# Transformer block with attention, gated linear attention and product-key expert layer

A Trainium2 kernel in Tile, and a series of changes to it. Each change is traced through the code, then its result is given.

The kernel runs 512 tokens of width 1024 through modulated norms, attention and gated linear attention mixers, a product-key expert layer and a final norm. For token blocks 0 to 2 the expert layer is dense: TensorE accumulates gated expert outputs chunk by chunk in six PSUM tiles `acc`, with operands split into high and low parts. Block 3 (`GB`) instead fetches expert rows by indirect DMA and VectorE dots and sums them into `gacc`; the last 48 dense tokens take their hidden values from gathered rows dotted with `xs0` and `xs1`. Routing, gate building and these dots are pieces of the generator `work`, during which `manual_schedule` keeps VectorE and GpSimd in code order while the other engines may be reordered; later it covers TensorE, ScalarE and the sync queue too. Tiles share slots by tag, each slot passing on when all accesses to the earlier tile are done.

## The inputs

The reference program's inputs, by name, type and shape:

~~~text
x: float32 [1, 512, 1024]
c: float32 [1, 1024]
w_ada: float32 [1, 1024, 6144]
b_ada: float32 [1, 6144]
norm1_w: float32 [1, 1024]
w_in: float32 [1, 1024, 2320]
attn_sinks: float32 [1, 8]
gla_gate_up: float32 [1, 16, 256]
gla_gate_bias: float32 [1, 256]
gla_norm_w: float32 [1, 128]
w_out: float32 [1, 1024, 1024]
norm2_w: float32 [1, 1024]
peer_wq: float32 [1, 1024, 2048]
peer_subkeys: float32 [1, 8, 2, 128, 128]
peer_u: float32 [1, 16384, 1024]
peer_v: float32 [1, 16384, 1024]
final_norm_w: float32 [1024]
~~~

## The kernel

This version passes the check below. Parts that the changes do not touch are left out, as marked.

~~~python
from contextlib import ExitStack, nullcontext
import concourse.bass as bass
import concourse.tile as tile
from concourse import mybir
from concourse._compat import with_exitstack
F32 = mybir.dt.float32
FR = mybir.dt.float32r
BF = mybir.dt.bfloat16
I32 = mybir.dt.int32
U32 = mybir.dt.uint32
AF = mybir.ActivationFunctionType
OP = mybir.AluOpType
AX = mybir.AxisListType
PSUM = bass.MemoryType.PSUM
P = 128
D = 1024
KD = 8
NT = 4
T = 512
EPS = 1e-6
NEG = -1.0e30
FMIN = -3.4028234663852886e38
TAU = 16.0
NL = 7
DENSE = (0, 1, 2)
TD = 128 * len(DENSE)
GB = 3
TG = 16
NGRP = TD // TG
SETS = ((TD - 48, 32), (TD - 16, 16))
TS = sum(n for c, n in SETS)
TU = TD - TS
NGU = TU // TG
SB = DENSE[-1]
ODD_AHEAD = tuple(range(20, 32))
AHEAD = tuple(c for m in range(P // 4) for c in (4 * m, 4 * m + 2) + ((4 * m + 1, 4 * m + 3) if m in ODD_AHEAD else ()))
RING = 6
GR, G2 = 5, 4
TCARGS = dict(schedule_with_timeline_sim=True)
@with_exitstack
def peer_block_kernel(ctx: ExitStack, tc: tile.TileContext, a: dict, out: bass.AP):
    nc = tc.nc
    cp = ctx.enter_context(tc.tile_pool(name="cp", bufs=1, side="left"))
    st = ctx.enter_context(tc.tile_pool(name="st", bufs=1, side="left"))
    dr = ctx.enter_context(tc.tile_pool(name="dr", bufs=1, space=bass.MemoryType.DRAM))
    ps = ctx.enter_context(tc.tile_pool(name="ps", bufs=2, space=PSUM, side="left"))
    nc.scalar.preload_act_table_set("natural_log_exp_and_others")
    ring = {}
    def raw(shape, name):
        return st.tile(shape, F32, tag="raw", bufs=3, name=name)
    def hilo(src, shape, name, lo_eng):
        pool, bufs = ring["hl"]
        hi = pool.tile(shape, FR, tag="hi", bufs=bufs, name=name + "h")
        lo = pool.tile(shape, FR, tag="lo", bufs=bufs, name=name + "l")
        nc.scalar.activation(hi, src, AF.Copy)
        lo_eng.tensor_tensor(lo, src, hi, OP.subtract)
        return hi, lo
    def mm3(acc, lh, ll, rh, rl, start, stop):
        nc.tensor.matmul(acc, lh, rh, start=start, stop=False)
        nc.tensor.matmul(acc, lh, rl, start=False, stop=False)
        return nc.tensor.matmul(acc, ll, rh, start=False, stop=stop)
    def bcast_load(t, src, n):
        return nc.sync.dma_start(t, bass.AP(tensor=src.tensor, offset=src.offset, ap=[[0, P], [1, n]]))
    def rstd_of(pool, ss, n, w, name):
        m = pool.tile([P, w], F32, name=name + "m", tag="rsm", bufs=2)
        y = pool.tile([P, w], F32, name=name + "y", tag="rsy", bufs=2)
        t = pool.tile([P, w], F32, name=name + "t", tag="rst", bufs=2)
# ... lines 68 to 75 left out
    cT = cp.tile([P, KD], F32, name="cT")
    nc.sync.dma_start(cT, a["cT"])
    vec = cp.tile([P, 48 + 8 + 8 + 2], F32, name="vec")
    nc.sync.dma_start(vec, a["vecT"])
    badaT, n1T, n2T, gbT = vec[:, 0:48], vec[:, 48:56], vec[:, 56:64], vec[:, 64:66]
    iop = cp.tile([P, P], I32, name="iop")
    nc.gpsimd.iota(iop, pattern=[[1, P]], base=0, channel_multiplier=-1)
    ident = cp.tile([P, P], F32, name="ident")
    nc.vector.tensor_scalar(ident, iop, 0.0, None, op0=OP.is_equal)
    ion = cp.tile([P, P], F32, name="ion")
    nc.gpsimd.iota(ion, pattern=[[1, P]], base=0, channel_multiplier=0, allow_small_or_imprecise_dtypes=True)
    iob = cp.tile([P, 16], BF, name="iob")
    nc.vector.tensor_copy(iob, ion[:, :16])
    ones = cp.tile([P, P], F32, name="ones")
    nc.vector.memset(ones, 1.0)
    sink = cp.tile([P, 8], F32, name="sink")
    gnw = cp.tile([P, P], F32, name="gnw")
    modT = cp.tile([P, 48], F32, name="modT")
    aT = cp.tile([P, 2, KD], F32, name="aT")
    scs = cp.tile([P, KD], F32, name="scs")
    x1d = dr.tile([NT, P, D], F32, name="x1d")
    fps = ExitStack()
    psf = fps.enter_context(tc.tile_pool(name="psf", bufs=1, space=PSUM, side="right"))
    BUFS = {"sc": 2, "pt": 1, "po": 1, "m": 2}
    banks = {"pool": psf}
    def bank(name, tag="m"):
        return banks["pool"].tile([P, 512], F32, tag=tag, bufs=BUFS[tag], name=name)
    def bank2(name):
        return psf.tile([P, 2, 512], F32, tag="sc2", bufs=1, name=name)
    def pbank(name):
        return ps.tile([P, 512], F32, tag="ph", name=name)
    frG_s, frT_s, frA_s = ExitStack(), ExitStack(), ExitStack()
    frG = frG_s.enter_context(tc.tile_pool(name="frG", bufs=1, side="right"))
    frT = frT_s.enter_context(tc.tile_pool(name="frT", bufs=1, side="right"))
    frA = frA_s.enter_context(tc.tile_pool(name="frA", bufs=1, side="right"))
    ring["hl"] = (frA, 3)
    qT = frT.tile([P, 4, T], F32, name="qT")
    kT = frT.tile([P, T], F32, name="kT")
    vN = frT.tile([P, NT, P], F32, name="vN")
    gate1b = frG.tile([P, D], F32, name="gate1b")
    la, gq, gk = [], [], []
    for i in range(2):
        for nm, lst in (("la", la), ("gq", gq), ("gk", gk)):
            lst.append(frG.tile([P, 2, 2, P], F32, tag="blk", bufs=6, name=f"{nm}{i}"))
    gv = [frG.tile([P, 512], F32, tag="gv", bufs=NT, name=f"gv{n}") for n in range(NT)]
    Eg = frG.tile([P, NL + 2, 512], F32, tag="Eg", bufs=1, name="Eg")
    gg = [Eg[:, n, :] for n in range(NT)]
    mixA = [frG.tile([P, 4, P], F32, tag="mixA", bufs=NT + 1, name=f"mixA{n}") for n in range(NT)]
# ... lines 124 to 127 left out
    glrT = frA.tile([16, T], F32, name="glrT")
    gup = frA.tile([16, 256], F32, name="gup")
    am = frT.tile([P, 256], BF, name="am")
    nc.vector.memset(am, 0.0)
    identb = frT.tile([P, P], BF, name="identb")
# ... lines 133 to 137 left out
    LW = range(2, NL)
    lm = frG.tile([P, NL + 1, 32], BF, name="lm")
    ia = frA.tile([P, 32], I32, tag="h32", bufs=4, name="ia")
    ib = frA.tile([P, 32], I32, tag="h32", bufs=4, name="ib")
# ... lines 142 to 144 left out
    xf = frA.tile([P, 2, 32], F32, name="xf")
# ... lines 146 to 155 left out
    sm = frG.tile([P, 256], F32, name="sm")
    nc.vector.memset(sm, 1.0)
    nc.vector.memset(sm.rearrange("p (a b) -> p a b", a=2)[:, :, 0:1], 0.0)
    S = [frG.tile([P, 2, P], F32, name=f"S{j}") for j in range(2)]
    for t in S:
        nc.gpsimd.memset(t, 0.0)
    atz = [frG.tile([P, 4, P], F32, name=f"at{i}") for i in range(NT)]
    atc = [frG.tile([P, 4, 32], F32, name=f"atc{i}") for i in range(2)]
# ... lines 164 to 169 left out
    def mod_part(v, pool, tag, bufs, pb=None, dst=None):
        acc = pool.tile([P, D], F32, tag=tag, bufs=bufs, name=f"macc{v}")
# ... lines 172 to 180 left out
        if dst is not None:
            ba = pool.tile([P, D], F32, tag=tag, bufs=bufs, name=f"ba{v}")
# ... lines 183 to 195 left out
    for n in range(NT):
        sq = frA.tile([P, D], F32, tag="m4", bufs=2, name=f"sqa{n}")
        ss = frA.tile([P, 2], F32, tag="ss", bufs=2, name=f"ssa{n}")
# ... lines 199 to 205 left out
    def x_transposes(ks):
        for k in ks:
            if k % 4 == 0:
                x_transposes.two = bank2(f"xt{k}")
            pt = x_transposes.two[:, k % 4] if k % 4 < 2 else bank(f"xt{k}", ("pt", "po")[k % 2])
            for n in range(NT):
                nc.tensor.transpose(pt[:, n * P:(n + 1) * P], xn[n][k // 4][:, k % 4 * P:(k % 4 + 1) * P], ident)
            xts.append(pt)
    x_transposes(range(4))
    hTh = frA.tile([P, KD, T], FR, name="hTh")
    hTl = frA.tile([P, KD, T], FR, name="hTl")
    mtb = bank("mt")
    def mod_half(v, half):
        acc = frA.tile([P, D], F32, tag="m4", bufs=2, name=f"macc{v}{half}")[:, :512]
# ... lines 220 to 242 left out
    def fetch(src, g, w, name):
        wraw[name, g] = raw([P, KD, w], f"{name}{g}")
        nc.sync.dma_start(wraw[name, g], src)
    for half in range(2):
# ... lines 247 to 254 left out
        for k in range(4 * half, 4 * half + 4):
            h32 = frA.tile([P, T], F32, tag="h32", bufs=4, name=f"h32_{k}")
# ... lines 257 to 262 left out
    wg = frA.tile([P, KD, 16], F32, name="wg")
    nc.sync.dma_start(wg, a["w_glr"])
    wgh = frA.tile([P, KD, 16], FR, name="wgh")
    wgl = frA.tile([P, KD, 16], FR, name="wgl")
# ... lines 267 to 271 left out
    def load_group(src, g, w, name, engs):
        if (name, g) not in wraw:
            fetch(src, g, w, name)
        r = wraw.pop((name, g))
        parts = []
        for s in range(2):
            parts.append(hilo(r[:, 4 * s:4 * s + 4, :], [P, 4, w], f"{name}{g}_{s}", engs[s]))
        return lambda k: (parts[k // 4][0][:, k % 4, :], parts[k // 4][1][:, k % 4, :])
# ... lines 280 to 303 left out
    def decays():
# ... lines 305 to 308 left out
        for j in range(2):
            pz = bank(f"pz{j}", ("pt", "po")[j])
            nc.tensor.matmul(pz, gup[:, j * P:(j + 1) * P], glrT, start=True, stop=True)
            z = frA.tile([P, T], F32, tag="h32", bufs=4, name=f"z{j}")
            e = frA.tile([P, T], F32, tag="h32", bufs=4, name=f"e{j}")
# ... lines 314 to 321 left out
    def attention(n):
        W = P if n == 0 else 256
# ... lines 324 to 327 left out
        for jj in range(2):
            sS = frT.tile([P, 4, W], F32, tag="sS", bufs=2, name=f"sS{n}{jj}")
# ... lines 330 to 339 left out
            mx = frT.tile([P, 4], F32, tag="mx", bufs=2, name=f"mx{n}{jj}")
            nmx = frT.tile([P, 4], F32, tag="nmx", bufs=2, name=f"nmx{n}{jj}")
            Z = frT.tile([P, 4], F32, tag="Z", bufs=2, name=f"Z{n}{jj}")
            es = frT.tile([P, 4], F32, tag="es", bufs=2, name=f"es{n}{jj}")
# ... lines 344 to 356 left out
            for hp in range(0, 4, per):
                heads = (0, 2, 1, 3)[hp:hp + per]
                PT = frT.tile([P, per, nh, P], F32, tag="PT", bufs=2, name=f"PT{n}{jj}{hp}")
# ... lines 360 to 372 left out
    def gla_prep(i):
        flat = lambda t: t.rearrange("p n j t -> p (n j t)")
        q, k = flat(gq[i]), flat(gk[i])
        b = frG.tile([P, 512], F32, tag="b", bufs=1, name=f"b{i}")
# ... lines 377 to 379 left out
        E = Eg
# ... lines 381 to 396 left out
        kl = frG.tile([P, 512], F32, tag="kl", bufs=2, name=f"kl{i}")
        qe = frG.tile([P, 512], F32, tag="qe", bufs=2, name=f"qe{i}")
        el = frG.tile([P, 4], F32, tag="el", bufs=2, name=f"el{i}")
# ... lines 400 to 442 left out
    def gla_state(n, gated):
# ... lines 444 to 453 left out
        if n < NT - 1:
# ... lines 455 to 457 left out
            kn = frG.tile([P, 256], F32, tag="kn", bufs=1, name=f"kn{n}")
# ... lines 459 to 469 left out
        sq = frG.tile([P, P], F32, tag="gsq", bufs=1, name=f"gsq{n}")
        ss = frG.tile([P, 4], F32, tag="gss", bufs=2, name=f"gss{n}")
# ... lines 472 to 483 left out
    def gla_gate(n):
# ... lines 485 to 489 left out
        gh = frG.tile([P, 512], FR, tag="gv", bufs=NT, name=f"gh{n}")
        gl = frG.tile([P, 512], FR, tag=("kl", "qe")[n % 2], bufs=2, name=f"gl{n}")
        nc.scalar.activation(gh, pt, AF.Copy)
        nc.vector.tensor_tensor(gl, pt, gh, OP.subtract)
        al = frG.tile([P, 4, P], FR, tag="mixA", bufs=NT + 1, name=f"al{n}")
        ah = frG.tile([P, 4, P], FR, tag="blk", bufs=6, name=f"ah{n}")
# ... lines 496 to 506 left out
    vT = frA.tile([P, T], F32, tag="h32", bufs=4, name="vT")
# ... lines 508 to 541 left out
    frW = frW_s.enter_context(tc.tile_pool(name="frW", bufs=1, side="right", reuse_waits="tile"))
    h2p = ctx.enter_context(tc.tile_pool(name="h2p", bufs=1, side="left", reuse_waits="tile"))
    h2Th = h2p.tile([P, KD, T], FR, name="h2Th")
    h2Tl = h2p.tile([P, KD, T], FR, name="h2Tl")
    h2n = h2p.tile([P, D], F32, name="h2n")
    ix_u = h2p.tile([P, P], I32, name="ix_u")
    ix_v = h2p.tile([P, P], I32, name="ix_v")
    gg_g = h2p.tile([P, P], F32, name="gg_g")
    hl = ctx.enter_context(tc.tile_pool(name="hl", bufs=1, side="left", reuse_waits="tile"))
    ring["hl"] = (hl, 4)
    def mixers(n0):
        pair = (n0, n0 + 1)
        x1s = []
        for n in pair:
            x1s.append(frW.tile([P, D], F32, tag="x1", bufs=4, name=f"x1_{n}"))
            nc.sync.dma_start(x1s[-1], a["x"][n * P:(n + 1) * P, :])
        for q in range(2):
# ... lines 559 to 569 left out
            for i, n in enumerate(pair):
                mg = frW.tile([P, 512], F32, tag="mg", bufs=2, name=f"mg{n}{q}")
# ... lines 572 to 575 left out
    def second_norm(n, x1):
        xn2 = frW.tile([P, D], F32, tag="xn2", bufs=2, name=f"xn2_{n}")
        nc.sync.dma_start(x1d[n], x1)
        ss = frW.tile([P, 1], F32, tag="ss", bufs=2, name=f"ssb{n}")
# ... lines 580 to 582 left out
        if n == 0:
            h32 = frW.tile([P, KD, P], F32, name="h2_0")
        else:
            if n == 1:
                second_norm.h32 = frG.tile([P, NL + 2, 512], F32, tag="Eg", bufs=1, name="h2_123")
# ... lines 588 to 613 left out
    gsp = dr.tile([P // 4, 2, P, 2, TU], F32, name="gsp")
    ges, last_gelu = {}, {}
    def u_load(c):
        u_part.raw[c % 2] = raw([P, 2, KD, P], f"u{c}")
        nc.sync.dma_start(u_part.raw[c % 2], a["uT"][c // 4 + (c % 2) * (P // 4)])
    def u_matmuls(c, uh, ul):
        ph = ps.tile([P, 512], F32, tag="ph", name=f"ph{c}")[:, :TU]
        for k in range(KD):
            end = mm3(ph, uh[:, k, :], ul[:, k, :], h2Th[:, k, :TU], h2Tl[:, k, :TU], k == 0, k == KD - 1)
        return ph, end
    def u_gelu(c, ph):
        ge = dnA.tile([P, NGU, TG], F32, tag="ge", bufs=RING, name=f"ge{c}")
        gef = ge.rearrange("p g t -> p (g t)")
        last_gelu["u"] = nc.scalar.activation(gef, ph, AF.Gelu)
        if c in AHEAD:
            nc.scalar.dma_start(gsp[c // 4, c % 2, :, c // 2 % 2], gef)
        else:
            ges[c] = ge
# ... lines 632 to 641 left out
    def u_ahead(upto, lo_eng=None):
        while u_ahead.n < min(upto, len(AHEAD)):
            u_part(AHEAD[u_ahead.n], lo_eng)
            u_ahead.n += 1
    u_ahead.n = 0
    def candidates(n, h0, nh):
        tv = TV[n].rearrange("p (h s) k -> p h s k", s=2)[:, h0:h0 + nh]
        v1, v2 = tv[:, :, 0, :], tv[:, :, 1, :]
        cas = rt.tile([P, nh, 80], F32, tag="ca", bufs=1, name=f"ca{n}{h0}")
# ... lines 651 to 706 left out
    def route_heads():
        g = rt.tile([P, NT, 16, 8], F32, name="g")
        kb = rt.tile([P, 2, NT, 16, 8], BF, name="kb")
        zz = rt.tile([P, NT, 8], F32, name="zz")
        tmp = rt.tile([P, 4, NT, 16, 8], F32, tag="gs", bufs=2, name="rtmp")
# ... lines 712 to 736 left out
        heads["ti"] = tib = rt.tile([P, NT, 2, 16, 8], BF, name="tib")
# ... lines 738 to 740 left out
    def route(n):
        kb = heads["kb"]
        tib = heads["ti"][:, n]
        I = rt.tile([P, 2, P], F32, tag="I", bufs=3, name=f"I{n}")
        ohs = []
        for s in range(2):
            oh = gp.tile([P, 16, P], BF, tag="gr", bufs=GR, name=f"oh{n}{s}")
            nc.vector.tensor_tensor(oh.rearrange("p c (k h) -> p c k h", h=8),
                                    kb[:, s, n, None].to_broadcast([P, 16, 16, 8]),
                                    ioc[:, :, None, :].to_broadcast([P, 16, 16, 8]), OP.is_equal)
            ohs.append(oh)
        yield 2.7, 0
        for s in range(2):
            o4 = ohs[s].rearrange("p c (k h) -> p c k h", h=8)
            nc.vector.tensor_tensor(o4, o4, tib[:, s, :, None, :].to_broadcast([P, 16, 16, 8]), OP.mult)
        yield 2.3, 0
        for w in (8, 4, 2):
            for oh in ohs:
                nc.vector.tensor_tensor(oh[:, :w], oh[:, :w], oh[:, w:2 * w], OP.add)
        for s in range(2):
            nc.vector.tensor_tensor(I[:, s], ohs[s][:, 0], ohs[s][:, 1], OP.add)
        gates[n] = heads["g"][:, n].rearrange("p k h -> p (k h)")
        I12[n] = I
        yield 2.6, 0
    def gathered_index():
        nc.vector.scalar_tensor_tensor(ix_u, I12[GB][:, 0], 128.0, I12[GB][:, 1], op0=OP.mult, op1=OP.add)
        odd = rt.tile([P, P], I32, name="odd")
        half = rt.tile([P, P], F32, tag="gr3", bufs=1, name="half")
        nc.vector.tensor_copy(odd, I12[GB][:, 1])
        nc.vector.tensor_scalar(odd, odd, 1, None, op0=OP.bitwise_and)
        nc.vector.tensor_copy(half, odd)
        nc.vector.scalar_tensor_tensor(half, half, -63.5, I12[GB][:, 0], op0=OP.mult, op1=OP.add)
        nc.vector.tensor_scalar(half, half, 2.0, None, op0=OP.mult)
        nc.vector.scalar_tensor_tensor(ix_v, I12[GB][:, 1], 128.0, half, op0=OP.mult, op1=OP.add)
        nc.vector.tensor_copy(gg_g, gates[GB])
        yield 0.8, 0
    CG = 8
    Gd = dr.tile([P // CG, P, NGRP, CG * TG], F32, name="Gd")
    BK = ("sc", "m", "pt", "po")
    trs = {}
    TB = 8
    def gate_transposes(n):
        t12 = rt.tile([P, P // 2, 2, 2], BF, tag="t12", bufs=2, name=f"t12{n}")
        for s in range(2):
            pt = bank(f"tr{s}{n}", BK[s])
            tr = nc.tensor.transpose(pt[:, :P], I12[n][:, s], ident)
            nc.scalar.activation(t12[:, :, s], pt[:, :P].rearrange("p (g r) -> p g r", r=2), AF.Copy)
        pt = bank(f"trg{n}", BK[2])
        nc.tensor.transpose(pt[:, :P], gates[n], ident)
        gp3 = rt.tile([P, P // 2, 3, 2], BF, tag="gp3", bufs=2, name=f"gp3{n}")
        r = rt.tile([P, P], F32, tag="gr3", bufs=1, name=f"gr3{n}")
        pair = lambda v: v.rearrange("p (g r) -> p g r", r=2)
        nc.scalar.activation(gp3[:, :, 0], pair(pt[:, :P]), AF.Copy)
        trs[n] = t12, gp3, pt, r
        gate_transposes.tr = gate_transposes.tr or tr
        yield 0, 0.6
    def gate_parts(n):
        gp3, pt, r = trs[n][1:]
        pair = lambda v: v.rearrange("p (g r) -> p g r", r=2)
        nc.vector.tensor_tensor(pair(r), pair(pt[:, :P]), gp3[:, :, 0], OP.subtract)
        nc.scalar.activation(gp3[:, :, 1], pair(r), AF.Copy)
        yield 0.25, 0
    def gate_rest(n):
        gp3, pt, r = trs[n][1:]
        pair = lambda v: v.rearrange("p (g r) -> p g r", r=2)
        nc.vector.tensor_tensor(gp3[:, :, 2], pair(r), gp3[:, :, 1], OP.subtract)
        yield 0.25, 0
    gate_transposes.tr = None
    def one_hot(n, g0):
        H = TB // 2
        o12 = gp.tile([P, H, 2, P, 2], BF, tag="gr", bufs=GR, name=f"o12_{n}{g0}")
# ... lines 812 to 816 left out
    def gate_group(bi, n, q):
        gp3 = trs[n][1]
        H = TB // 2
        if q % 2 == 0:
            gate_group.gs = rt.tile([P, P // CG, 2, CG, TG], F32, tag="gs", bufs=2, name=f"gs{n}{q}")
        gs = gate_group.gs
        for t0 in range(0, TG, TB):
            g0 = (q * TG + t0) // 2
            o12 = gate_group.next or one_hot(n, g0)
            gate_group.next = one_hot(n, g0 + H) if g0 + H < P // 2 else None
            yield 1.14, 0
            o2 = rt.tile([P, H, 3, P, 2], BF, tag="o2", bufs=3, name=f"o2_{n}{q}{t0}")
            nc.vector.tensor_tensor(o2, o12[:, :, 1, None].to_broadcast([P, H, 3, P, 2]),
                                    gp3[:, g0:g0 + H, :, None].to_broadcast([P, H, 3, P, 2]), OP.mult)
            for f in range(TB // 4):
                pt = bank(f"pg{n}{q}{t0}{f}", BK[f]).rearrange("p (a b) -> p a b", a=4)
                for i in range(4):
                    g, r = divmod(4 * f + i, 2)
                    for m in range(3):
                        nc.tensor.matmul(pt[:, i, :], o12[:, g, 0, :, r], o2[:, g, m, :, r],
                                         start=(m == 0), stop=(m == 2))
                nc.scalar.activation(gs[:, :, q % 2, :, t0 + 4 * f:t0 + 4 * f + 4].rearrange("p c i a -> p a c i"),
                                     pt.rearrange("p a (c i) -> p a c i", c=P // CG), AF.Copy)
            yield 1.68, 1.4
        k = bi * (P // TG) + q
        if k >= NGRP - 2:
            (nc.scalar if k == NGRP - 1 else nc.sync).dma_start(Gd[:, :, k].rearrange("c p e -> p c e"),
                                                                 gs[:, :, q % 2].rearrange("p c i t -> p c (i t)"))
        elif q % 2:
            nc.sync.dma_start(Gd[:, :, k - 1:k + 1].rearrange("c p g e -> p c (g e)"),
                              gs.rearrange("p c g i t -> p c (g i t)"))
    gate_group.next = None
    sp = {}
    def sp_rows(i):
        c0, n = SETS[i]
        w = gp.tile([P, KD, P // n, n], F32, tag="gr", bufs=GR, name=f"spw{i}")
        rows = lambda t: t[:, :, None, c0:c0 + n].to_broadcast([P, KD, P // n, n])
        nc.vector.tensor_tensor(w, rows(h2Th), rows(h2Tl), OP.add)
        xs = rt.tile([P, D], F32, tag="xs", bufs=1, name=f"xs{i}")
        for half in range(2):
            pt = bank(f"xs{i}{half}", BK[2 + half])
            for k in range(4):
                nc.tensor.transpose(pt[:, k * P:(k + 1) * P], w[:, 4 * half + k].rearrange("p r t -> p (r t)"), ident)
            nc.scalar.activation(xs[:, half * 512:(half + 1) * 512], pt, AF.Copy)
        sp["x", i] = xs
        yield 1.2, 1.0
    def sp_index(i):
        c0, n = SETS[i]
        s0 = c0 - (TD - P)
        if i == 0:
            sp["e"] = rt.tile([P, P], I32, name="spe")
            nc.vector.scalar_tensor_tensor(sp["e"], I12[SB][:, 0], 128.0, I12[SB][:, 1], op0=OP.mult, op1=OP.add)
        sp["ix", i] = rt.tile([P, n], I32, name=f"spix{i}")
        sp["g", i] = rt.tile([P, n], F32, name=f"spg{i}")
        sp["hid", i] = rt.tile([P, n], F32, name=f"sphid{i}")
        for src, key, dt in ((sp["e"], "ix", I32), (gates[SB], "g", F32)):
            if i == 0:
                for r in range(P // n):
                    nc.sync.dma_start(sp[key, i][r * n:(r + 1) * n], src[s0:s0 + n, r * n:(r + 1) * n])
            else:
                d = dr.tile([P // n, n, n], dt, name=f"d{key}{i}")
                nc.sync.dma_start(d.rearrange("r t j -> t r j"), src[s0:s0 + n].rearrange("t (r j) -> t r j", j=n))
                nc.sync.dma_start(sp[key, i], d.rearrange("r t j -> (r t) j"))
        if i == 0:
            for j in range(3):
                sp_gather(j)
        yield 0.3, 0
    sp_all = [(i, j) for i, (c, n) in enumerate(SETS) for j in range(n)]
    def sp_gather(m):
        i, j = sp_all[m]
        sp[m] = rt.tile([P, D], F32, tag="spr", bufs=3, name=f"spr{m}")
        nc.gpsimd.indirect_dma_start(out=sp[m], out_offset=None, in_=a["u"],
                                     in_offset=bass.IndirectOffsetOnAxis(ap=sp["ix", i][:, j:j + 1], axis=0))
    def sp_dot(m):
        i, j = sp_all[m]
        r = sp.pop(m)
        nc.vector.scalar_tensor_tensor(r, r, 1.0, sp["x", i], op0=OP.mult, op1=OP.mult,
                                       accum_out=sp["hid", i][:, j:j + 1])
        if m + 3 < TS:
            sp_gather(m + 3)
        yield 1.15, 0
    def sp_finish(i):
        c0, n = SETS[i]
        s0 = c0 - (TD - P)
        hd = sp["hid", i]
        nc.scalar.activation(hd, hd, AF.Gelu)
        nc.vector.tensor_tensor(hd, hd, sp["g", i], OP.mult)
        if i == 0:
            for r in range(P // n):
                nc.sync.dma_start(gates[SB][s0:s0 + n, r * n:(r + 1) * n], hd[r * n:(r + 1) * n])
        else:
            d = dr.tile([P // n, n, n], F32, name=f"dhid{i}")
            nc.sync.dma_start(d.rearrange("r t j -> (r t) j"), hd)
            nc.sync.dma_start(gates[SB][s0:s0 + n].rearrange("t (r j) -> t r j", j=n), d.rearrange("r t j -> t r j"))
        yield 0.2, 0
    NS = P
    hid = h2p.tile([P, P], F32, name="hid")
    hg = h2p.tile([P, P + 48], F32, name="hg")[:, :P]
    def gather_tile(name):
        gather_tile.k += 1
        if gather_tile.k % (GR + G2) < GR:
            return gp.tile([P, D], F32, tag="gr", bufs=GR, name=name)
        return dn.tile([P, D], F32, tag="gr2", bufs=G2, name=name)
    gather_tile.k = -1
    EARLY = 8
    def fetch_u(s):
        ur = gather_tile(f"gu{s}") if s >= EARLY else gp.tile([P, D], F32, tag="gr", bufs=GR, name=f"gu{s}")
        nc.gpsimd.indirect_dma_start(out=ur, out_offset=None, in_=a["u"],
                                     in_offset=bass.IndirectOffsetOnAxis(ap=ix_u[:, s:s + 1], axis=0))
        fetched[s] = ur
    fetched = {}
    def gather_u(s):
        if s not in fetched:
            fetch_u(s)
        ur = fetched.pop(s)
        nc.vector.scalar_tensor_tensor(ur, ur, 1.0, h2n, op0=OP.mult, op1=OP.mult, accum_out=hid[:, s:s + 1])
        if s % 8 == 7:
            dots.append(slice(s - 7, s + 1))
    dots = []
    def activate():
        while dots:
            sl = dots.pop(0)
            last_gelu["hg"] = nc.scalar.activation(hg[:, sl], hid[:, sl], AF.Gelu)
            waiting.append(sl)
    waiting = []
    def weigh():
        while waiting:
            sl = waiting.pop(0)
            nc.vector.tensor_tensor(hg[:, sl], hg[:, sl], gg_g[:, sl], OP.mult)
            weigh.n = sl.stop
    weigh.n = 0
    def gather_v(s):
# ... lines 949 to 952 left out
        if s == 0:
            nc.vector.tensor_scalar(gacc, vr, hg[:, 0:1], None, op0=OP.mult)
        else:
            nc.vector.scalar_tensor_tensor(gacc, vr, hg[:, s:s + 1], gacc, op0=OP.mult, op1=OP.add)
    gathers = [(-1, gather_u, s) for s in range(EARLY)]
    gathers += [((s - EARLY) * 0.88 / (NS - EARLY), gather_u, s) for s in range(EARLY, NS)]
    gathers += [((s + 0.5) / NS, gather_v, s) for s in range(NS)]
    gathers = [g[1:] for g in sorted(gathers, key=lambda g: g[0])]
    def gather_to(upto):
        while gather_to.n < min(upto, len(gathers)):
            f, s = gathers[gather_to.n]
            f(s)
            gather_to.n += 1
# ... lines 966 to 972 left out
    gp = ctx.enter_context(tc.tile_pool(name="gp", bufs=1, side="left", reuse_waits="tile"))
    dnA = ctx.enter_context(tc.tile_pool(name="dnA", bufs=1, side="left", reuse_waits="tile"))
    rt_s = ExitStack()
    rt = rt_s.enter_context(tc.tile_pool(name="rt", bufs=1, side="right", reuse_waits="tile"))
    best = rt.tile([P, 3, D], F32, tag="gs", bufs=2, name="best")
# ... lines 978 to 980 left out
    qsc = rt.tile([P, 4, D], F32, tag="gs", bufs=2, name="qsc")
# ... lines 982 to 985 left out
    TV = [TVa[:, n] for n in range(NT)]
    TI = [TIa[:, n] for n in range(NT)]
    BV = [BVa[:, 0, n] for n in range(NT)]
    BP = [BVa[:, 1, n].bitcast(U32) for n in range(NT)]
    SKR = [msc[:, i * 256:(i + 1) * 256].rearrange("p (s k) -> p s k", s=2) for i in range(2)]
    SC2 = [msc[:, 512 + i * P:512 + (i + 1) * P] for i in range(2)]
    CB = [msc[:, 768 + i * 80:768 + (i + 1) * 80] for i in range(2)]
    WQ_U, LAST_U, LEAD_U, UCOST = 11, 2, 4.0, 24 * (TU / 2400 + 0.0133)
    for h in range(8):
# ... lines 995 to 997 left out
        if h == 2:
            iot = rt.tile([P, P, 2], BF, name="iot")
            nc.gpsimd.iota(iot, pattern=[[1, P], [0, 2]], base=0, channel_multiplier=0,
                           allow_small_or_imprecise_dtypes=True)
            ioc = rt.tile([P, 16, 8], BF, name="ioc")
            nc.gpsimd.iota(ioc, pattern=[[1, 16], [0, 8]], base=0, channel_multiplier=0,
                           allow_small_or_imprecise_dtypes=True)
        if h == 4:
            mod_part(5, gp, "gr", GR, bank2("mt5")[:, 0])
    u_ahead(WQ_U, nc.gpsimd)
    fps.close()
    bks = ExitStack()
    banks["pool"] = bks.enter_context(tc.tile_pool(name="psg", bufs=1, space=PSUM, side="right", reuse_waits="tile"))
    def chain(*gens):
        for g in gens:
            yield from g
    def ahead(s0, n):
        for s in range(s0, s0 + n):
            fetch_u(s)
        yield 0, 0
    def dots_of(s0, n):
        weigh()
        gather_to(s0 + n)
        activate()
        yield 1.15 * n, 0
    def woven(n, rows, extra):
        for q in range(P // TG):
            for i, piece in enumerate(gate_group(DENSE.index(n), n, q)):
                yield piece
                if rows:
                    yield from rows.pop(0)
            if q in extra:
                yield from chain(*extra[q])
    n0 = SETS[0][1]
    rows = [sp_dot(m) for m in range(n0)] + [sp_rows(1)] + [sp_dot(m) for m in range(n0, TS)]
    head = (route(SB), sp_index(0), sp_rows(0), route(0), gate_transposes(0), route(1), gate_parts(0), gate_rest(0))
    first_block = {1: [sp_index(1)], 3: [gate_transposes(1)], 5: [gate_parts(1)], 6: [gate_rest(1)]}
    second_block = {0: [sp_finish(0)], 1: [route(GB)], 2: [gathered_index()], 4: [sp_finish(1)],
                    6: [gate_transposes(SB)], 7: [gate_parts(SB), gate_rest(SB)]}
    third_block = {}
    places = [(third_block, q) for q in range(P // TG - 1 - EARLY // 2, P // TG)]
    for i, (block, q) in enumerate(places):
        pieces = block.setdefault(q, [])
        if i:
            pieces.append(dots_of(2 * i - 2, 2))
        if i < EARLY // 2:
            pieces.append(ahead(2 * i, 2))
    assert EARLY == 2 * len(places) - 2
    work = chain(route_heads(), *head, woven(0, rows, first_block), woven(1, rows, second_block),
                 woven(SB, [], third_block))
    NL_U = len(AHEAD) - LAST_U
    DVE_ALL = 11 + 4 * 7.6 + 3 + 1.15 * TS + 2.82 * 2 * NGRP + 1.15 * EARLY + 1.14 * (NL_U - WQ_U)
    PE_ALL = 1.4 * 2 * NGRP + 3 + UCOST * (NL_U - WQ_U)
    ctx.enter_context(tc.manual_schedule(engines={mybir.EngineType.DVE, mybir.EngineType.Pool}))
    d = p = 0.0
    first = None
    for dd, pp in work:
        d, p = d + dd, p + pp
        while u_ahead.n < NL_U and p * DVE_ALL < (d + LEAD_U) * PE_ALL:
            if gate_transposes.tr is not None and first is None:
                first = u_part(AHEAD[u_ahead.n], after=gate_transposes.tr)
                u_ahead.n += 1
            else:
                u_ahead(u_ahead.n + 1)
            d, p = d + 1.14, p + UCOST
    assert not rows
    u_ahead(P)
    ctx.enter_context(tc.manual_schedule(engines={mybir.EngineType.PE, mybir.EngineType.Activation, mybir.EngineType.SP}))
    rt_s.close()
    bks.close()
    dn = ctx.enter_context(tc.tile_pool(name="dn", bufs=1, side="right", reuse_waits="tile"))
    pacc = ctx.enter_context(tc.tile_pool(name="pacc", bufs=1, space=PSUM, side="right", reuse_waits="tile"))
    acc = [pacc.tile([P, 512], F32, name=f"acc{i}") for i in range(2 * len(DENSE))]
    fwb = dn.tile([P, D], F32, name="fwb")
    gacc = dn.tile([P, D], F32, name="gacc")
    vPc = a["vP"].rearrange("(c i j) d -> c i j d", i=P, j=2)
    LEAD, LAST, LAST_G = 8, 4, 125
    rest = [c for c in range(1, P, 2) if c not in AHEAD]
    xs = [("u", c) for c in rest if c <= LEAD]
    for c in range(0, P, 2):
        if c + 1 + LEAD in rest:
            xs.append(("u", c + 1 + LEAD))
        xs += [("v", c), ("v", c + 1)]
    step = {x: i for i, x in enumerate(xs)}
    first_v, last_g = step["v", 0], step["v", LAST_G]
    rate = {"u": (0.385 * 3.68 - 0.5) / 0.524, "v": (0.385 * 4.146 - 0.88) / 0.524}
    share = [rate[k] if first_v + 2 <= i <= last_g else 0 for i, (k, c) in enumerate(xs)]
    due = [EARLY + int((len(gathers) - EARLY) * sum(share[:i + 1]) / sum(share) + 1e-6) for i in range(len(xs))]
    class Ring:
        def __init__(self, make, bufs):
            self.make, self.bufs, self.freed = make, bufs, []
        def free(self, i):
            return len(self.freed) < self.bufs or self.freed[-self.bufs] <= i
        def take(self, name, freed):
            self.freed.append(freed)
            return self.make(name)
    raws = Ring(lambda name: raw([P, 2, D], name), 3)
    vraws = Ring(lambda name: dn.tile([P, 2, D], F32, tag="vraw", bufs=2, name=name), 2)
    gels = Ring(lambda name: dn.tile([P, 2, TU], F32, tag="gel", bufs=2, name=name), 2)
    odds = Ring(lambda name: dnA.tile([P, NGU, TG], F32, tag="ge", bufs=RING, name=name), RING)
    grs = Ring(lambda name: dn.tile([P, NGRP, CG, TG], F32, tag="gring", bufs=2, name=name), 2)
    urest = [c for c in rest if c // 2 % 2 == 0]
    vrest, grest, orest, jrest = list(range(0, P, 2)), list(range(0, P, 4)), [c for c in AHEAD if c % 2], list(range(P // CG))
    uraw, vraw, gel, gates_r = {}, {}, {}, {}
    def load_u():
        c = urest.pop(0)
        u = raws.take(f"u{c}", step["u", c + 2]).rearrange("p j (k e) -> p j k e", k=KD)
        nc.sync.dma_start(u, a["uT"][c // 4 + P // 4])
        uraw[c], uraw[c + 2] = u[:, 0], u[:, 1]
    def load_v(ring):
        c = vrest.pop(0)
        v = ring.take(f"v{c}", step["v", c + 1])
        nc.sync.dma_start(v, vPc[c // 2])
        vraw[c], vraw[c + 1] = v[:, 0], v[:, 1]
    def load_gel():
        c = grest.pop(0)
        t = gels.take(f"gel{c}", step["v", c + 2])
        nc.sync.dma_start(t, gsp[c // 4, 0])
        for j in range(2):
            gel[c + 2 * j] = t[:, j].rearrange("p (g t) -> p g t", g=NGU)
    def load_odd():
        c = orest.pop(0)
        ges[c] = odds.take(f"geo{c}", step["v", c])
        nc.sync.dma_start(ges[c].rearrange("p g t -> p (g t)"), gsp[c // 4, 1, :, c // 2 % 2])
    def load_gates():
        j = jrest.pop(0)
        t = gates_r[j] = grs.take(f"gr{j}", step["v", j * CG + CG - 1])
        flat = lambda h: t[h].rearrange("p g c t -> p g (c t)")
        if j == 0:
            for h, eng in ((slice(0, 64), nc.sync), (slice(64, P), nc.gpsimd)):
                eng.dma_start(flat(h), Gd[j, h])
        else:
            nc.sync.dma_start(flat(slice(0, P)), Gd[j])
    def loads(i):
        at = lambda x, n: step[x] <= i + n
        if i == 1:
            load_gel()
# ... lines 1135 to 1154 left out
    def halves(shape, name):
        return [hl.tile(shape, FR, tag=tag, bufs=bufs, name=name + tag[0]) for tag in ("hi", "lo")]
    ready, phs = {}, {}
    grp = lambda t: t.rearrange("p (g t) -> p g t", g=NGRP)
    def prep(i, extra=()):
        k, c = xs[i]
        weigh()
        if k == "u":
            src = uraw.pop(c)
            h, l = halves([P, KD, P], f"uc{c}")
            nc.scalar.activation(h, src, AF.Copy)
        else:
            src = vraw.pop(c)
            h, l = halves([P, D], f"vc{c}")
            A = gates_r[c // CG][:, :, c % CG, :]
            nc.vector.tensor_tensor(A[:, :NGU], (gel if c % 2 == 0 else ges).pop(c), A[:, :NGU], OP.mult)
            nc.scalar.activation(h, src, AF.Copy)
            Ah = dn.tile([P, TD], FR, tag="Ah", bufs=4, name=f"Ah{c}")
            Al = dn.tile([P, TD], FR, tag="Al", bufs=4, name=f"Al{c}")
            nc.scalar.activation(grp(Ah), A, AF.Copy)
        activate()
        gather_to(due[i])
        for piece in extra:
            piece()
        nc.vector.tensor_tensor(l, src, h, OP.subtract)
        if k == "u":
            ready[i] = h, l
        else:
            nc.vector.tensor_tensor(grp(Al), A, grp(Ah), OP.subtract)
            ready[i] = c, Ah, Al, h, l
        loads(i)
    def v_matmuls(parts, blocks=range(len(DENSE)), qs=(0, 1)):
        for c, Ah, Al, vh, vl in parts:
            for i in blocks:
                for q in qs:
                    mm3(acc[2 * i + q], Ah[:, i * P:(i + 1) * P], Al[:, i * P:(i + 1) * P],
                        vh[:, q * 512:(q + 1) * 512], vl[:, q * 512:(q + 1) * 512], c == 0, c == P - 1)
    def spare(name):
        return gp.tile([P, D], F32, tag="gr", bufs=GR, name=name)
    def spare2(name):
        return dn.tile([P, D], F32, tag="gr2", bufs=G2, name=name)
    def half(t, q):
        return t[:, q * 512:(q + 1) * 512]
    gate2b = h2n
    fin = {}
    def open_block(n, y, xr):
        nc.sync.dma_start(xr, x1d[n])
        fin[n] = [y, xr, dn.tile([P, 5], F32, tag=f"sm{n}", bufs=1, name=f"sm{n}")]
    def close_half(n, src, q):
        y, xr, ss = fin[n][:3]
        nc.vector.tensor_tensor(half(y, q), src, half(gate2b, q), OP.mult)
        nc.vector.tensor_tensor(half(y, q), half(y, q), half(xr, q), OP.add)
        nc.scalar.activation(half(xr, q), half(y, q), AF.Square, accum_out=ss[:, q:q + 1])
    def root(n):
        ss = fin[n][2]
        m, r = ss[:, 2:3], ss[:, 3:4]
        nc.vector.tensor_tensor(ss[:, 0:1], ss[:, 0:1], ss[:, 1:2], OP.add)
        nc.vector.tensor_scalar(m, ss[:, 0:1], 1.0 / D, EPS, op0=OP.mult, op1=OP.add)
        nc.scalar.activation(r, m, AF.Ln)
        nc.scalar.activation(r, r, AF.Exp, scale=-0.5)
        fin[n] += [m, r]
    def refine(n):
        m, r = fin[n][3:5]
        t = fin[n][2][:, 4:5]
        nc.vector.scalar_tensor_tensor(t, r, r, m, op0=OP.mult, op1=OP.mult)
        nc.vector.tensor_scalar(t, t, -0.5, 1.5, op0=OP.mult, op1=OP.add)
        nc.vector.tensor_tensor(r, r, t, OP.mult)
    def weighted(n, q, w):
        nc.vector.tensor_tensor(half(w, q), half(fin[n][0], q), half(fwb, q), OP.mult)
    def scaled(n, q, w):
        nc.scalar.activation(half(w, q), half(w, q), AF.Copy, scale=fin[n][4])
        store(n, q, w, nc.scalar)
    def store(n, q, t, eng=None):
        (eng or nc.sync).dma_start(out[n * P:(n + 1) * P, q * 512:(q + 1) * 512], half(t, q))
    def finish(n):
        y, r = fin[n][0], fin[n][4]
        for q in range(2):
            nc.vector.scalar_tensor_tensor(half(y, q), half(y, q), r, half(fwb, q), op0=OP.mult, op1=OP.mult)
            store(n, q, y)
    def gate2_rows():
        gate2_rows.dg = dg = spare("dg").rearrange("p (k e) -> p k e", k=KD)
        nc.vector.tensor_tensor(dg, ident[:, None, :].to_broadcast([P, KD, P]),
                                modT[:, 40:48, None].to_broadcast([P, KD, P]), OP.mult)
    def gate2_sums():
        assert all(f is gather_v for f, s in gathers[gather_to.n:])
        for q in range(2):
            pb = pbank(f"g2b{q}")
            for i in range(4):
                nc.tensor.matmul(pb[:, i * P:(i + 1) * P], ones, gate2_rows.dg[:, 4 * q + i, :], start=True, stop=True)
            nc.scalar.activation(half(gate2b, q), pb, AF.Copy)
    def table():
        assert weigh.n == NS and not rest_u
        nc.scalar.preload_act_table_set("natural_log_exp_and_others")
        open_block(GB, spare("y3"), spare("xf3"))
        for n in DENSE[:2]:
            fin[n] = spare(f"xf{n}")
            nc.sync.dma_start(fin[n], x1d[n])
    extras = {
        step["v", LAST_G - 4]: [gate2_rows],
        step["v", LAST_G + 1]: [table],
    }
    rest_u = set(rest)
    load_u()
    load_u()
    load_u()
    end = step["v", P - LAST]
    prep(0)
    prep(1)
    for i in range(end):
        if i + 2 < len(xs):
            prep(i + 2, extras.get(i + 2, ()))
        k, c = xs[i]
        if i == step["v", LAST_G - 4]:
            gate2_sums()
        if i == step["v", 16]:
            bcast_load(fwb, a["fw"], D)
        if k == "u":
            phs[c] = u_matmuls(c, *ready.pop(i))[0]
            u_gelu(c, phs.pop(c))
            odds.freed.append(step["v", c])
            rest_u.discard(c)
        else:
            v_matmuls([ready.pop(i)])
    for i in range(end + 2, len(xs)):
        prep(i, extras.get(i, ()))
    for q in range(2):
        close_half(GB, half(gacc, q), q)
    root(GB)
    refine(GB)
    finish(GB)
    last = [ready.pop(i) for i in range(end, len(xs))]
    v_matmuls(last[:3], (0,))
    v_matmuls(last[3:], (0,))
# ... lines 1288 to 1290 left out
    dn.tile([P, 32], F32, name="gap")
    n0, n1, n2 = DENSE
    x0, x1 = fin[n0], fin[n1]
    for n, y, xr in ((n0, spare("y0"), x0), (n1, spare2("y1"), x1)):
        fin[n] = [y, xr, dn.tile([P, 5], F32, tag=f"sm{n}", bufs=1, name=f"sm{n}")]
    open_block(n2, spare2("y2"), spare("xf2"))
    w2 = spare("w2")
    w1 = spare2("w1")
    close_half(n0, acc[0], 0)
    close_half(n0, acc[1], 1)
    root(n0)
    close_half(n1, acc[2], 0)
    refine(n0)
    finish(n0)
    close_half(n1, acc[3], 1)
    root(n1)
    close_half(n2, acc[4], 0)
    weighted(n1, 0, w1)
    refine(n1)
    scaled(n1, 0, w1)
    weighted(n1, 1, w1)
    scaled(n1, 1, w1)
    weighted(n2, 0, w2)
    close_half(n2, acc[5], 1)
    weighted(n2, 1, w2)
    root(n2)
    refine(n2)
    scaled(n2, 0, w2)
    nc.vector.tensor_scalar(half(w2, 1), half(w2, 1), fin[n2][4], None, op0=OP.mult)
    store(n2, 1, w2)
def layouts(inp):
# ... lines 1322 to 1328 left out
    o["b_ada"] = c(g["b_ada"])
    t = lambda v: v.reshape(-1, P).T
    o["vecT"] = c(np.concatenate([t(g["b_ada"][0]), t(g["norm1_w"][0]), t(g["norm2_w"][0]),
                                  t(g["gla_gate_bias"][0])], axis=1))
# ... lines 1333 to 1343 left out
    o["gup"] = c(g["gla_gate_up"][0])
    rows = np.concatenate([perm, ar(512, 1024)])
    o["w_out"] = c(g["w_out"][0][rows].reshape(KD, P, D).transpose(1, 0, 2))
    o["wq"] = c(g["peer_wq"][0].reshape(KD, P, 8, 256).transpose(2, 1, 0, 3))
    o["skT"] = c(g["peer_subkeys"][0].reshape(16, P, P).transpose(2, 0, 1))
# ... lines 1349 to 1353 left out
_OUT = (T, D)
def kernel(**inputs):
# ... lines 1356 to 1362 left out
    for name, arr in layouts(inputs).items():
        arrays[f"in_{name}_dram"] = arr
        aps[name] = nc.dram_tensor(f"in_{name}_dram", arr.shape, _mybir.dt.from_np(arr.dtype),
                                   kind="ExternalInput").ap()
    o = nc.dram_tensor("out_0_dram", _OUT, F32, kind="ExternalOutput").ap()
# ... lines 1368 to 1372 left out
~~~

## The check

Each version is built for the chip and then run in the instruction-level simulator with its race detector on. The run must end, and the outputs must be finite and agree with the reference within bounds. A version can fail by a data race (a PSUM bank conflict among them), a semaphore race, a deadlock, NaN or inf, wrong values, a read of memory that it has not written, or a refusal by the build. The simulator fills memory that was never written with NaN and refuses most reads of bytes that still belong to an earlier tile. Tile gives a tile its slot at its first write; tiles of one tag take their slots in the order in which the code first writes them, while other ready work may be reordered; a deadlock over slots is found when the kernel is built.

## Change 1, to the kernel above

~~~diff
--- before.py
+++ after.py
@@ -852,7 +852,7 @@
         w = gp.tile([P, KD, P // n, n], F32, tag="gr", bufs=GR, name=f"spw{i}")
         rows = lambda t: t[:, :, None, c0:c0 + n].to_broadcast([P, KD, P // n, n])
         nc.vector.tensor_tensor(w, rows(h2Th), rows(h2Tl), OP.add)
-        xs = rt.tile([P, D], F32, tag="xs", bufs=1, name=f"xs{i}")
+        xs = rt.tile([P, D], F32, name="xs0") if i == 0 else gp.tile([P, D], F32, tag="gr", bufs=GR, name=f"xs{i}")
         for half in range(2):
             pt = bank(f"xs{i}{half}", BK[2 + half])
             for k in range(4):
@@ -1071,7 +1071,7 @@
     fwb = dn.tile([P, D], F32, name="fwb")
     gacc = dn.tile([P, D], F32, name="gacc")
     vPc = a["vP"].rearrange("(c i j) d -> c i j d", i=P, j=2)
-    LEAD, LAST, LAST_G = 8, 4, 125
+    LEAD, LAST, LAST_G = 8, 4, 123
     rest = [c for c in range(1, P, 2) if c not in AHEAD]
     xs = [("u", c) for c in rest if c <= LEAD]
     for c in range(0, P, 2):
@@ -1277,11 +1277,6 @@
             v_matmuls([ready.pop(i)])
     for i in range(end + 2, len(xs)):
         prep(i, extras.get(i, ()))
-    for q in range(2):
-        close_half(GB, half(gacc, q), q)
-    root(GB)
-    refine(GB)
-    finish(GB)
     last = [ready.pop(i) for i in range(end, len(xs))]
     v_matmuls(last[:3], (0,))
     v_matmuls(last[3:], (0,))
~~~

The change makes `xs0` an untagged `rt` tile, moves `xs1` into the `gr` ring of `gp`, lowers `LAST_G` from 125 to 123, and deletes the calls that close, normalise and store block `GB` after the last `prep`. Two things are to be checked: whether `xs1` gets and gives back a `gr` slot in step with the ring's other tiles, and whether every row block of `out` is stored.

`rows` holds `sp_dot(0)` to `sp_dot(31)`, then `sp_rows(1)`, and `woven` takes one entry after each of a group's four pieces. The first block's eight groups use up the 32 dots, so `sp_rows(1)` falls after the first piece of the second block. Two `o12`, `spw1` and `xs1` then take four of the `GR = 5` slots, and `gate_parts(1)` has already let go of the `pt` bank. At `route(GB)`, after group 1, `xs1`, two `oh` and two `o12` make five. `sp_dot(47)` ends `xs1` in group 4. The ring holds.

Rows `n * P` to `(n + 1) * P` of `out` are written by `store(n, ...)`. The tail calls `finish(n0)`, `scaled` for `n1` and `n2`, and `store(n2, 1, w2)`, with `n0, n1, n2 = DENSE`: blocks 0, 1 and 2. The store of block 3 was in the deleted `finish(GB)`. `table` still runs `open_block(GB, ...)`, which loads `xf3` and stores nothing. Rows 384 to 511 are never written, and the simulator has filled them with NaN.

Verdict: it produces NaN or inf.

Result: the version produced NaN or inf.

~~~text
output 0 (1, 512, 1024): relative error nan (under 2e-2 is asked for); farthest at (0, 384, 0): nan for 6.240981101989746; 131072 of 524288 elements are not finite
~~~

## Change 2, to the kernel above

~~~diff
--- before.py
+++ after.py
@@ -852,7 +852,7 @@
         w = gp.tile([P, KD, P // n, n], F32, tag="gr", bufs=GR, name=f"spw{i}")
         rows = lambda t: t[:, :, None, c0:c0 + n].to_broadcast([P, KD, P // n, n])
         nc.vector.tensor_tensor(w, rows(h2Th), rows(h2Tl), OP.add)
-        xs = rt.tile([P, D], F32, tag="xs", bufs=1, name=f"xs{i}")
+        xs = rt.tile([P, D], F32, name="xs0") if i == 0 else gp.tile([P, D], F32, tag="gr", bufs=GR, name=f"xs{i}")
         for half in range(2):
             pt = bank(f"xs{i}{half}", BK[2 + half])
             for k in range(4):
@@ -898,6 +898,7 @@
     def sp_finish(i):
         c0, n = SETS[i]
         s0 = c0 - (TD - P)
+        sp.pop(("x", i))
         hd = sp["hid", i]
         nc.scalar.activation(hd, hd, AF.Gelu)
         nc.vector.tensor_tensor(hd, hd, sp["g", i], OP.mult)
@@ -1024,21 +1025,26 @@
         for q in range(P // TG):
             for i, piece in enumerate(gate_group(DENSE.index(n), n, q)):
                 yield piece
-                if rows:
-                    yield from rows.pop(0)
+                if i and rows:
+                    yield from sp_dot(rows.pop(0))
             if q in extra:
                 yield from chain(*extra[q])
-    n0 = SETS[0][1]
-    rows = [sp_dot(m) for m in range(n0)] + [sp_rows(1)] + [sp_dot(m) for m in range(n0, TS)]
-    head = (route(SB), sp_index(0), sp_rows(0), route(0), gate_transposes(0), route(1), gate_parts(0), gate_rest(0))
-    first_block = {1: [sp_index(1)], 3: [gate_transposes(1)], 5: [gate_parts(1)], 6: [gate_rest(1)]}
+    def between(work, n):
+        for piece in work:
+            yield piece
+            for _ in range(n):
+                yield from sp_dot(rows.pop(0))
+    rows = list(range(TS))
+    head = (route(SB), sp_index(0), sp_rows(0), between(route(0), 2), gate_transposes(0), between(route(1), 2),
+            gate_parts(0), gate_rest(0))
+    first_block = {1: [sp_index(1)], 2: [sp_rows(1)], 3: [gate_transposes(1)], 5: [gate_parts(1)], 6: [gate_rest(1)]}
     second_block = {0: [sp_finish(0)], 1: [route(GB)], 2: [gathered_index()], 4: [sp_finish(1)],
                     6: [gate_transposes(SB)], 7: [gate_parts(SB), gate_rest(SB)]}
     third_block = {}
     places = [(third_block, q) for q in range(P // TG - 1 - EARLY // 2, P // TG)]
     for i, (block, q) in enumerate(places):
         pieces = block.setdefault(q, [])
-        if i:
+        if 0 < i < EARLY // 2:
             pieces.append(dots_of(2 * i - 2, 2))
         if i < EARLY // 2:
             pieces.append(ahead(2 * i, 2))
@@ -1071,7 +1077,7 @@
     fwb = dn.tile([P, D], F32, name="fwb")
     gacc = dn.tile([P, D], F32, name="gacc")
     vPc = a["vP"].rearrange("(c i j) d -> c i j d", i=P, j=2)
-    LEAD, LAST, LAST_G = 8, 4, 125
+    LEAD, LAST, LAST_G = 8, 4, 123
     rest = [c for c in range(1, P, 2) if c not in AHEAD]
     xs = [("u", c) for c in rest if c <= LEAD]
     for c in range(0, P, 2):
@@ -1252,6 +1258,9 @@
     extras = {
         step["v", LAST_G - 4]: [gate2_rows],
         step["v", LAST_G + 1]: [table],
+        step["v", LAST_G + 2]: [lambda: [close_half(GB, half(gacc, q), q) for q in range(2)]],
+        step["v", LAST_G + 3]: [lambda: root(GB)],
+        step["v", LAST_G + 4]: [lambda: refine(GB), lambda: finish(GB)],
     }
     rest_u = set(rest)
     load_u()
@@ -1277,11 +1286,6 @@
             v_matmuls([ready.pop(i)])
     for i in range(end + 2, len(xs)):
         prep(i, extras.get(i, ()))
-    for q in range(2):
-        close_half(GB, half(gacc, q), q)
-    root(GB)
-    refine(GB)
-    finish(GB)
     last = [ready.pop(i) for i in range(end, len(xs))]
     v_matmuls(last[:3], (0,))
     v_matmuls(last[3:], (0,))
~~~

The change moves `xs1` into the `gr` ring, re-spaces `sp_dot` and `sp_rows(1)`, drops the last `dots_of`, and closes block `GB` from `extras` with `LAST_G` at 123. Two things are to be checked: whether each `sp_dot` follows its `sp_rows` and precedes its `sp_finish` with `gr` slots to spare, and whether `gacc` and `gate2b` are complete when `close_half(GB, ...)` reads them.

`between` spends six dots in each of `route(0)` and `route(1)`, behind `sp_rows(0)`; `woven` spends three per group. `sp_rows(1)` follows group 2 of the first block, and dot 32 is the third of group 6. `sp_finish(0)` follows dot 38, and dot 47 ends group 3 of the second block, ahead of `sp_finish(1)`. At `sp_rows(1)` the `pt` bank is free: `gate_parts(0)` ran in `head` and `gate_transposes(1)` comes a group later. The five `gr` slots are all taken at `route(GB)`, by `xs1`, two `oh` and two `o12`, and VectorE is done with the `oh` before the next `o12` is asked for.

For `c >= 72`, `step["v", c]` is `c + 40`. `share` ends at step 163, so `due[163]` is 8 + 248 = 256 and `prep(163)` emits the last `gather_v`; `gu6` and `gu7` were dotted in `prep(0)`, where `due` is 8. `gate2_sums` runs in loop pass 159, after `prep(161)`. `table` loads `xf3` in `prep(164)`. `close_half(GB, ...)` stands in `prep(165)`, `root` in `prep(166)` and `finish` in `prep(167)`, so every write of `gacc` and `gate2b` precedes the reads.

Verdict: it passes the check.

Result: the version passed the check.

## Change 3, to the kernel above

~~~diff
--- before.py
+++ after.py
@@ -852,7 +852,7 @@
         w = gp.tile([P, KD, P // n, n], F32, tag="gr", bufs=GR, name=f"spw{i}")
         rows = lambda t: t[:, :, None, c0:c0 + n].to_broadcast([P, KD, P // n, n])
         nc.vector.tensor_tensor(w, rows(h2Th), rows(h2Tl), OP.add)
-        xs = rt.tile([P, D], F32, tag="xs", bufs=1, name=f"xs{i}")
+        xs = rt.tile([P, D], F32, name="xs0") if i == 0 else gp.tile([P, D], F32, tag="gr", bufs=GR, name=f"xs{i}")
         for half in range(2):
             pt = bank(f"xs{i}{half}", BK[2 + half])
             for k in range(4):
@@ -898,6 +898,7 @@
     def sp_finish(i):
         c0, n = SETS[i]
         s0 = c0 - (TD - P)
+        sp.pop(("x", i))
         hd = sp["hid", i]
         nc.scalar.activation(hd, hd, AF.Gelu)
         nc.vector.tensor_tensor(hd, hd, sp["g", i], OP.mult)
@@ -1038,7 +1039,7 @@
     places = [(third_block, q) for q in range(P // TG - 1 - EARLY // 2, P // TG)]
     for i, (block, q) in enumerate(places):
         pieces = block.setdefault(q, [])
-        if i:
+        if 0 < i < EARLY // 2:
             pieces.append(dots_of(2 * i - 2, 2))
         if i < EARLY // 2:
             pieces.append(ahead(2 * i, 2))
@@ -1071,7 +1072,7 @@
     fwb = dn.tile([P, D], F32, name="fwb")
     gacc = dn.tile([P, D], F32, name="gacc")
     vPc = a["vP"].rearrange("(c i j) d -> c i j d", i=P, j=2)
-    LEAD, LAST, LAST_G = 8, 4, 125
+    LEAD, LAST, LAST_G = 8, 4, 123
     rest = [c for c in range(1, P, 2) if c not in AHEAD]
     xs = [("u", c) for c in rest if c <= LEAD]
     for c in range(0, P, 2):
@@ -1252,6 +1253,9 @@
     extras = {
         step["v", LAST_G - 4]: [gate2_rows],
         step["v", LAST_G + 1]: [table],
+        step["v", LAST_G + 2]: [lambda: [close_half(GB, half(gacc, q), q) for q in range(2)]],
+        step["v", LAST_G + 3]: [lambda: root(GB)],
+        step["v", LAST_G + 4]: [lambda: refine(GB), lambda: finish(GB)],
     }
     rest_u = set(rest)
     load_u()
@@ -1277,11 +1281,6 @@
             v_matmuls([ready.pop(i)])
     for i in range(end + 2, len(xs)):
         prep(i, extras.get(i, ()))
-    for q in range(2):
-        close_half(GB, half(gacc, q), q)
-    root(GB)
-    refine(GB)
-    finish(GB)
     last = [ready.pop(i) for i in range(end, len(xs))]
     v_matmuls(last[:3], (0,))
     v_matmuls(last[3:], (0,))
~~~

The change moves `xs1` into the `gr` ring, pops `sp["x", i]` in `sp_finish`, drops the last `dots_of`, sets `LAST_G` to 123, and closes block `GB` from `extras`. Two things are to be checked: whether the `gr` ring can hold `xs1` until its last `sp_dot` beside the other tiles, and whether `gacc`, `gate2b` and the activation table are ready when the `GB` steps run.

`woven` takes one entry of `rows` per piece, four per group. Dots 0 to 31 fill the first block; `sp_rows(1)` follows the first piece of the second, and dot 47 the first piece of its group 4. `sp_finish(0)` and `sp_finish(1)` pop their entries after groups 0 and 4, behind the dots that use them. `gate_parts(1)` has freed `pt`, so `xs1` waits for no later VectorE work. The ring of five is full at `route(GB)`: `xs1`, two `oh`, two `o12`. In the third block `gu6` and `gu7` stand beside three `o12` at most, and `prep(0)`, where `due` is 8, dots them.

For `c >= 72`, `step["v", c]` is `c + 40`. `due[163]` is 256, so `gacc` is finished in `prep(163)`. `gate2_sums` fills `gate2b` in loop pass 159. `gather_u(127)` falls in `prep(153)` and its `Gelu` in `prep(154)`, ahead of the table preload in `prep(164)`, which also loads `xf3`. Then `close_half` runs in `prep(165)`, `root` with `Ln` and `Exp` in `prep(166)`, and `finish` in `prep(167)`, the last step.

Verdict: it passes the check.

Result: the version passed the check.

## Change 4, on top of change 2

~~~diff
--- before.py
+++ after.py
@@ -1037,7 +1037,7 @@
     rows = list(range(TS))
     head = (route(SB), sp_index(0), sp_rows(0), between(route(0), 2), gate_transposes(0), between(route(1), 2),
             gate_parts(0), gate_rest(0))
-    first_block = {1: [sp_index(1)], 2: [sp_rows(1)], 3: [gate_transposes(1)], 5: [gate_parts(1)], 6: [gate_rest(1)]}
+    first_block = {1: [sp_index(1)], 3: [gate_transposes(1)], 4: [sp_rows(1)], 5: [gate_parts(1)], 6: [gate_rest(1)]}
     second_block = {0: [sp_finish(0)], 1: [route(GB)], 2: [gathered_index()], 4: [sp_finish(1)],
                     6: [gate_transposes(SB)], 7: [gate_parts(SB), gate_rest(SB)]}
     third_block = {}
~~~

The change moves `sp_rows(1)` from group 2 to group 4 of the first block, after `gate_transposes(1)` and before `gate_parts(1)`. Two things are to be checked: whether `sp_rows(1)` still precedes the first `sp_dot` that reads `xs1`, and whether `xs1` can take its `gr` slot, given the `pt` bank held by `trg1`, without waiting on DVE work that itself waits for a later `gr` tile.

Twelve dots run in `head` and three per group follow, so `sp_dot(32)`, the first to read `xs1`, is the third dot of group 6. `sp_rows(1)`, after group 4, still precedes it.

`BUFS["pt"]` is 1. `gate_transposes(1)`, after group 3, puts `trg1` there, and its last reader is the VectorE subtract in `gate_parts(1)`, after group 5. The transposes into `xs10` must wait for that subtract. The first write of `xs1` in code order is the copy of those transposes.

Group 5 opens with `gate_group.next = one_hot(n, g0 + H)`, with `g0` 40: the `o12` for 44 is the next `gr` tile after `xs1`. `spw1` and two `o12` hold three of five slots, yet tiles of one tag are first written in code order, so this `o12` waits for `xs1`. The multiply into `o2` at `t0` 8 reads it on VectorE, which keeps code order, and `gate_parts(1)` stands behind. `xs1` waits for `pt`, `pt` for `gate_parts(1)`, that for the `o12`, and the `o12` for `xs1`.

Verdict: it deadlocks.

Result: the version deadlocked.

~~~text
DeadlockException: Deadlock detected!
Tile u92_6750 (needed by I-6751, InstDMACopy from kernel.py::618) is waiting for a slot of tag 'raw' of pool 'st' (bufs=3); all of that tag's slots are held by u85_6354, u88_6497, u89_6606.
Tile spr30_6419 (needed by I-6422, InstDMACopy from kernel.py::888) is waiting for a slot of tag 'spr' of pool 'rt' (bufs=3); all of that tag's slots are held by spr27_6225, spr28_6266, spr29_6333.
Tile xs10_6340 (needed by I-6341, InstMatmult from kernel.py::859) is waiting for a slot of tag 'pt' of pool 'psg' (bufs=1); all of that tag's slots are held by trg1_6186.
Tile ph88_6503 (needed by I-6504, InstMatmult from kernel.py::59) is waiting for a slot of tag 'ph' of pool 'ps' (bufs=2); all of that tag's slots are held by ph85_6360, ph87_6429.
[cut]
~~~

## Change 5, on top of change 3

~~~diff
--- before.py
+++ after.py
@@ -1039,7 +1039,7 @@
     places = [(third_block, q) for q in range(P // TG - 1 - EARLY // 2, P // TG)]
     for i, (block, q) in enumerate(places):
         pieces = block.setdefault(q, [])
-        if 0 < i < EARLY // 2:
+        if i:
             pieces.append(dots_of(2 * i - 2, 2))
         if i < EARLY // 2:
             pieces.append(ahead(2 * i, 2))
@@ -1281,6 +1281,11 @@
             v_matmuls([ready.pop(i)])
     for i in range(end + 2, len(xs)):
         prep(i, extras.get(i, ()))
+    for q in range(2):
+        close_half(GB, half(gacc, q), q)
+    root(GB)
+    refine(GB)
+    finish(GB)
     last = [ready.pop(i) for i in range(end, len(xs))]
     v_matmuls(last[:3], (0,))
     v_matmuls(last[3:], (0,))
~~~

The change restores the last `dots_of` in the third block and adds the closing, normalising and storing of block `GB` after the last `prep`, keeping the same steps in `extras`. Two things are to be checked: whether `xf3` holds the rows of `x1d[GB]` at every `close_half(GB, ...)`, and whether `gu6` and `gu7` are fetched before, and dotted exactly once by, `dots_of(6, 2)` or `prep`.

For `c >= 72`, `step["v", c]` is `c + 40`, so the `extras` entries close block `GB` in `prep(165)`, take `root` in `prep(166)` and `finish` in `prep(167)`. `open_block(GB, ...)` runs once, in `table` at `prep(164)`, and loads `xf3` from `x1d[3]`. `close_half` computes `y` as `gacc * gate2b + xr`, and its last line, `nc.scalar.activation(half(xr, q), half(y, q), AF.Square, ...)`, writes the squares of `y` over `xr`. After `prep(167)` the added lines call `close_half(GB, ...)` again. Now `xf3` holds those squares instead of the residual rows, so `y` becomes `gacc * gate2b + y²`. `root` and `refine` normalise that sum, and the second `finish(GB)` stores it over rows 384 to 511 of `out`, which already held the right values.

`ahead(6, 2)` fetches `gu6` and `gu7` after group 6 of the third block. `dots_of(6, 2)`, after group 7, runs `gather_to(8)`, which dots both and leaves `gather_to.n` at 8. `due[0]` is 8, so `prep(0)` repeats nothing. That place holds, but block 3 ends finite and wrong.

Verdict: it gives wrong values.

Result: the version gave wrong values.

~~~text
output 0 (1, 512, 1024): relative error 7.113e-01 (under 2e-2 is asked for); farthest at (0, 411, 867): 636.813720703125 for -246.03819274902344
~~~

## Change 6, on top of change 2

~~~diff
--- before.py
+++ after.py
@@ -852,7 +852,7 @@
         w = gp.tile([P, KD, P // n, n], F32, tag="gr", bufs=GR, name=f"spw{i}")
         rows = lambda t: t[:, :, None, c0:c0 + n].to_broadcast([P, KD, P // n, n])
         nc.vector.tensor_tensor(w, rows(h2Th), rows(h2Tl), OP.add)
-        xs = rt.tile([P, D], F32, name="xs0") if i == 0 else gp.tile([P, D], F32, tag="gr", bufs=GR, name=f"xs{i}")
+        xs = rt.tile([P, D], F32, tag="xs", bufs=1, name=f"xs{i}")
         for half in range(2):
             pt = bank(f"xs{i}{half}", BK[2 + half])
             for k in range(4):
~~~

The change puts `xs0` and `xs1` back under the single-buffer `xs` tag of `rt`, leaving `sp_rows(1)` in group 2 of the first block. Two things are to be checked: whether every `sp_dot` of the first set reads `xs0` before `xs1` replaces it, and whether the `pt` bank used by `sp_rows(1)` is free for `gate_transposes(1)` without waiting on DVE work placed after `gate_parts(1)`.

Twelve dots run in `head` and three per group after that, so `sp_dot(31)`, the last reader of `xs0`, is the second dot of group 6. `sp_rows(1)` follows group 2. The `xs` tag has `bufs=1`, so the ScalarE copy that first writes `xs1` waits until `sp_dot(31)` is done. No dot can read a replaced `xs0`.

The `pt` bank is free at `sp_rows(1)`, since `gate_parts(0)` ran in `head`, and the transposes fill `xs10` there. The reader of `xs10` is the copy into `xs1`, so the single `pt` slot stays taken as long as that copy waits. `gate_transposes(1)`, after group 3, needs the same slot for `trg1`. The subtract in `gate_parts(1)`, after group 5, reads `trg1` on VectorE, and `manual_schedule` keeps VectorE in code order, so group 6 stands behind it.

The circle is closed: `xs1` waits for the one `xs` slot held by `xs0`, `xs0` for `sp_dot(31)`, `sp_dot(31)` for `gate_parts(1)`, that for `trg1`, `trg1` for the one `pt` slot held by `xs10`, and `xs10` for the copy into `xs1`.

Verdict: it deadlocks.

Result: the version deadlocked.

~~~text
DeadlockException: Deadlock detected!
Tile xs1_6003 (needed by I-6009, InstActivation from kernel.py::860) is waiting for a slot of tag 'xs' of pool 'rt' (bufs=1); all of that tag's slots are held by xs0_4938.
Tile trg1_6201 (needed by I-6202, InstMatmult from kernel.py::789) is waiting for a slot of tag 'pt' of pool 'psg' (bufs=1); all of that tag's slots are held by xs10_6004.
Tile u93_6862 (needed by I-6863, InstDMACopy from kernel.py::618) is waiting for a slot of tag 'raw' of pool 'st' (bufs=3); all of that tag's slots are held by u88_6497, u89_6606, u92_6750.
Tile spr33_6600 (needed by I-6603, InstDMACopy from kernel.py::888) is waiting for a slot of tag 'spr' of pool 'rt' (bufs=3); all of that tag's slots are held by spr30_6419, spr31_6458, spr32_6493.
[cut]
~~~
